# A change to a kernel

A Trainium2 kernel in Tile for eight cores. Each change is traced through the code before it is run; then its result is given, and at the end why.

## The inputs

From the reference program:

~~~python
D_MODEL = 2048
BATCH = 1
SEQ = 512
DEPTH = 1
GRID_W = 64
ROPE_THETA = 10000.0
RMS_EPS = 1e-6
Q_BLOCK = 128
N_HEADS_A = 8
N_KV_A = 2
HEAD_DIM_A = 128
GROUPS_A = N_HEADS_A // N_KV_A
N_HEADS_B = 8
Q_LORA = 512
KV_LORA = 512
NOPE_DIM_B = 128
ROPE_DIM_B = 64
V_DIM_B = 128
QK_DIM_B = NOPE_DIM_B + ROPE_DIM_B
D_FF = ((8 * D_MODEL // 3 + 255) // 256) * 256
PLE_DIM = 256
COL_SIZES = (
    N_HEADS_A * HEAD_DIM_A,
    N_KV_A * HEAD_DIM_A,
    N_KV_A * HEAD_DIM_A,
    Q_LORA,
    KV_LORA,
    ROPE_DIM_B,
    D_MODEL,
    D_MODEL,
)
IN_COLS = sum(COL_SIZES)
SPLITS = tuple(int(s) for s in np.cumsum(COL_SIZES)[:-1])
kernel_name = "hybrid_gqa_mla_gated_encoder_block"
_drawn_inputs = setup_float32
def setup_float32(seed: int = 0) -> dict:
    key = jax.random.key(0)
    ks = jax.random.split(key, 32)
    f32 = jnp.float32
    def w(k, shape, fan_in):
        return jax.random.normal(k, shape, f32) * (fan_in ** -0.5)
    def gain(k, n):
        return 1.0 + 0.02 * jax.random.normal(k, (DEPTH, n), f32)
    return {
        "x": jax.random.normal(ks[0], (BATCH, SEQ, D_MODEL), f32),
        "p": jax.random.normal(ks[1], (DEPTH, BATCH, SEQ, PLE_DIM), f32),
        "g_mix": gain(ks[2], D_MODEL),
        "w_in": w(ks[3], (DEPTH, D_MODEL, IN_COLS), D_MODEL),
        "q_norm_a": gain(ks[4], HEAD_DIM_A),
        "k_norm_a": gain(ks[5], HEAD_DIM_A),
        "q_a_norm": gain(ks[6], Q_LORA),
        "w_q_b": w(ks[7], (DEPTH, Q_LORA, N_HEADS_B * QK_DIM_B), Q_LORA),
        "kv_a_norm": gain(ks[8], KV_LORA),
        "w_kv_b": w(ks[9], (DEPTH, KV_LORA, N_HEADS_B * (NOPE_DIM_B + V_DIM_B)), KV_LORA),
        "w_a_out": w(ks[10], (DEPTH, N_HEADS_A * HEAD_DIM_A, D_MODEL), N_HEADS_A * HEAD_DIM_A),
        "w_b_out": w(ks[11], (DEPTH, N_HEADS_B * V_DIM_B, D_MODEL), N_HEADS_B * V_DIM_B),
        "w_o": w(ks[12], (DEPTH, D_MODEL, D_MODEL), D_MODEL),
        "g_ffn": gain(ks[13], D_MODEL),
        "w_gate_up": w(ks[14], (DEPTH, D_MODEL, 2 * D_FF), D_MODEL),
        "w_down": w(ks[15], (DEPTH, D_FF, D_MODEL), D_FF),
        "g_ple": gain(ks[16], D_MODEL),
        "w_ple_gate": w(ks[17], (DEPTH, D_MODEL, D_MODEL), D_MODEL),
        "w_ple_proj": w(ks[18], (DEPTH, PLE_DIM, D_MODEL), PLE_DIM),
        "g_ple_post": gain(ks[19], D_MODEL),
        "g_final": 1.0 + 0.02 * jax.random.normal(ks[20], (D_MODEL,), f32),
    }
def setup_float32(seed=0):
    import zlib
    import numpy as np
    out = dict(_drawn_inputs(seed))
    spreads = {}
    factors = {'g_mix': 8.0,
     'q_norm_a': 8.0,
     'k_norm_a': 8.0,
     'q_a_norm': 8.0,
     'kv_a_norm': 8.0,
     'g_ffn': 4.1,
     'g_ple': 64.0,
     'g_ple_post': 55.248,
     'g_final': 8.263}
    for name, (base, spread) in spreads.items():
        noise = np.random.default_rng([zlib.crc32(name.encode()), seed]).standard_normal(out[name].shape)
        drawn = base * np.exp(spread * noise) if base else spread * noise
        out[name] = __import__('jax').numpy.asarray(drawn.astype(out[name].dtype))
    for name, factor in factors.items():
        out[name] = (out[name] * factor).astype(out[name].dtype)
    return out
def setup_inputs():
    return {k: jnp.asarray(v).astype(jnp.bfloat16) for k, v in setup_float32(0).items()}
~~~

## The kernel

This version passes the check below.

~~~python
import numpy as np
import concourse.bass as bass
from concourse import mybir
from concourse.libnrt import PhysicalAddress, get_dma_mask_from_physical, logical_to_physical_core_id
F32 = mybir.dt.float32
BF = mybir.dt.bfloat16
F16 = mybir.dt.float16
FR = mybir.dt.float32r
ALU = mybir.AluOpType
ACT = mybir.ActivationFunctionType
AX = mybir.AxisListType
EPS = 1e-6
ALL = ("core_a", "core_b", "hbm")
def input_shard_spec():
    return {
        "w_q_b": (None, None, ALL),
        "w_kv_b": (None, None, ALL),
        "w_a_out": (None, None, ALL),
        "w_b_out": (None, None, ALL),
        "w_o": (None, None, ALL),
        "w_down": (None, None, ALL),
        "w_ple_gate": (None, None, ALL),
        "w_ple_proj": (None, None, ALL),
        "g_ffn": (None, ALL),
        "g_ple": (None, ALL),
        "g_ple_post": (None, ALL),
        "g_final": (ALL,),
    }
def rope_tables():
    row = np.repeat(np.arange(8, dtype=np.float32), 64)
    col = np.tile(np.arange(64, dtype=np.float32), 8)
    def cs(d):
        half = d // 2
        inv = (1.0 / (np.float32(10000.0) ** (np.arange(0, half, 2, dtype=np.float32) / half))).astype(np.float32)
        a = np.stack([row[:, None] * inv[None], col[:, None] * inv[None]], 1).astype(np.float32)
        return np.cos(a), np.sin(a)
    ca, sa = cs(128)
    cb, sn = cs(64)
    cbf = np.stack([cb, cb], 2).reshape(512, 64)
    sbf = np.stack([-sn, sn], 2).reshape(512, 64)
    t = np.concatenate([ca.reshape(512, 64), sa.reshape(512, 64), cbf, sbf], 1).astype(np.float32)
    return t.reshape(4, 128, 256).transpose(1, 0, 2).reshape(128, 1024).copy()
def kernel(tc, ins, outs):
    nc = tc.nc
    out = outs[0]
    G8 = [list(range(8))]
    V, A, T, P, SY = nc.vector, nc.scalar, nc.tensor, nc.gpsimd, nc.sync
    pid = nc.partition_id()
    rope_d = nc.inline_tensor(rope_tables(), name="rope_c")
    ET = mybir.EngineType
    sync_dep = lambda a, b, why: tc.add_manual_dep(
        a.ins, b.ins.name, mybir.DependencyInfo(mybir.DependencyClass.Sync, mybir.DependencyReason.DATA), reason=why
    )
    with (
        tc.sbuf_pool(name="main", bufs=1) as mp,
        tc.psum_pool(name="ps", bufs=8) as pp,
        tc.manual_schedule(engines={ET.PE, ET.Activation, ET.DVE, ET.Pool, ET.SP}),
    ):
        cnt = [0]
        wpool = [None]
        def sb(shape, dt, name, pool=None):
            return (pool or mp).tile(shape, dt, name=name)
        def wk(shape, dt, tag):
            cnt[0] += 1
            return wpool[0].tile(shape, dt, name=f"{tag}{cnt[0]}", tag=tag)
        def bank(shape, dt=F32):
            cnt[0] += 1
            return pp.tile(shape, dt, name=f"ps{cnt[0]}", tag="b")
        chain = []
        def load(dst, src, after=None, depth=2):
            i = SY.dma_start(dst, src)
            if len(chain) >= depth:
                sync_dep(i, chain[-depth], "load throttle")
            if after is not None:
                sync_dep(i, after, "load after exchange")
            chain.append(i)
            return i
        s1cm = tc.sbuf_pool(name="s1", bufs=1, side="right")
        s1 = s1cm.__enter__()
        w1cm = tc.sbuf_pool(name="w1", bufs=2, side="right")
        w1 = w1cm.__enter__()
        wpool[0] = w1
        s0cm = tc.sbuf_pool(name="s0", bufs=1)
        s0 = s0cm.__enter__()
        big = sb([128, 6 * 4096], F16, "big")
        off = [0]
        def carve(shape, dt):
            n = int(np.prod(shape[1:])) * mybir.dt.size(dt) // 2
            ap = big[:, off[0] : off[0] + n]
            off[0] += n
            assert off[0] <= 6 * 4096
            if dt != F16:
                ap = ap.bitcast(dt)
            return ap if len(shape) == 2 else ap.rearrange("p (a b) -> p a b", a=shape[1])
        wz = sb([128, 512], BF, "wz", s0)
        V.memset(wz[:], 0.0)
        actw = sb([128, 1], F32, "actw")
        xs = sb([128, 1024], BF, "xs", s0)
        xq = pid // 2
        xh = pid % 2
        identf = sb([128, 128], F32, "identf")
        grow = sb([16, 128], BF, "grow", s0)
        growl = sb([8, 128], BF, "growl", s0)
        rope = carve([128, 4, 256], F32)
        SY.dma_start(rope, rope_d[:, :].rearrange("p (t c) -> p t c", t=4))
        SY.dma_start(xs[:], ins["x"][0, bass.ds(xq * 128, 128), bass.ds(xh * 1024, 1024)])
        A.dma_start(grow[:], ins["g_mix"][0].rearrange("(a p) -> a p", p=128))
        A.dma_start(growl[0:4, :], ins["q_a_norm"][0].rearrange("(a p) -> a p", p=128))
        A.dma_start(growl[4:8, :], ins["kv_a_norm"][0].rearrange("(a p) -> a p", p=128))
        onesf = sb([128, 128], F32, "onesf")
        V.memset(onesf[:], 1.0)
        P.affine_select(identf[:], onesf[:], [[-1, 128]], ALU.is_equal, 0.0, base=0, channel_multiplier=1)
        A.activation(actw[:], wz[:, 0:1], ACT.Exp)
        gqk = sb([128, 2, 128], BF, "gqk", s1)
        warm = bank([128, 512])
        for _ in range(10):
            T.matmul(warm[:], wz[:, 0:128], wz[:], start=True, stop=True)
        win = ins["w_in"][0].rearrange("(k p) c -> p k c", p=128)
        wtq = sb([128, 16, 128], BF, "wtq", s0)
        wtk = sb([128, 16, 72], BF, "wtk", s0)
        wl = sb([128, 16, 128], BF, "wl", s0)
        wg = carve([128, 16, 512], BF)
        wgA = wg.rearrange("p (h k) c -> p h k c", h=2)
        winA = win.rearrange("p (h k) c -> p h k c", h=2)
        def load_wgA(q):
            return [(wgA[:, h, q * 4 : q * 4 + 4, 0:256], winA[:, h, q * 4 : q * 4 + 4, bass.ds(pid * 256 + 2624, 256)]) for h in range(2)]
        for d, src in load_wgA(0):
            SY.dma_start(d, src)
        wlA = wl[:].rearrange("p (h k) c -> p h k c", h=2)
        def load_wl(q):
            return [(wlA[:, h, q * 4 : q * 4 + 4, :], winA[:, h, q * 4 : q * 4 + 4, bass.ds(pid * 128 + 1536, 128)]) for h in range(2)]
        for d, src in load_wl(0):
            chain.append(SY.dma_start(d, src))
        xTp = [carve([128, 8, 256], F16) for _ in range(4)]
        xo = sb([128, 4, 256], BF, "xo")
        wq = sb([128, 4, 192], BF, "wq", s1)
        wkv = sb([128, 4, 256], BF, "wkv", s1)
        mhalf = sb([128, 16], F32, "mhalf")
        P.memset(mhalf[:], -0.5)
        grows = sb([128, 4, 256], BF, "grows")
        ringA = [sb([128, 4096], F16, f"ringA{h}") for h in range(2)]
        ringB = [sb([128, 4224], F16, "ringB0"), sb([128, 4608], F16, "ringB1")]
        rA = [ringA[q // 2][:, (q % 2) * 2048 : (q % 2) * 2048 + 2048].rearrange("p (s c) -> p s c", s=8) for q in range(4)]
        rB = [ringB[q // 2][:, (q % 2) * 2048 : (q % 2) * 2048 + 2048].rearrange("p (s c) -> p s c", s=8) for q in range(4)]
        lg = ringB[0][:].rearrange("p (s c) -> p s c", s=8)
        tmg = ringB[1][:].bitcast(F32).rearrange("p (s c) -> p s c", s=8)
        sst_shape = lambda i, q: (8, 2 if i == 2 else 1)
        sst = [[sb([128, *sst_shape(i, q)], F32, f"sst{i}{q}") for q in range(4)] for i in range(3)]
        sse_g = sb([128, 8, 4], F32, "sse_g")
        ssk_g = sb([128, 8, 4], F32, "ssk_g")
        actg = [[big[:, (h * 3 + g) * 4096 : (h * 3 + g + 1) * 4096].rearrange("p (s c) -> p s c", s=8) for g in range(3)] for h in range(2)]
        for q in range(4):
            V.memset(sst[2][q][:], 0.0)
        cc1 = tc.collective(
            replica_groups=G8,
            shared_outs=[sse_g[:], ringA[0][:], ringA[1][:], ringB[0][:], ringB[1][:]]
            + [a[:] for b in sst for a in b]
            + [ssk_g[:]]
            + [big[:, 6 * 4096 - 2 : 6 * 4096]],
            sems=48,
        )
        cc = cc1.__enter__()
        sems = list(cc.sems)
        def bcast(dst, src):
            s = sems.pop(0)
            if src.dtype == F16:
                dst, src = dst.bitcast(mybir.dt.uint16), src.bitcast(mybir.dt.uint16)
            inc = cc.remote_dma_broadcast_einops(dst, src, remote_sem=s, repeat="R p f -> S p R f")
            cc.wait_inc(s, inc, acquire=[dst])
        def send0(*pairs):
            s = sems.pop(0)
            for arm in tc.SwitchCoreId([ET.Pool], n=256):
                r = arm.logical % 8
                phys = [logical_to_physical_core_id(arm.logical - r + i, arm.node_id_4, trn_type="TRN2") for i in range(8)]
                masks = [get_dma_mask_from_physical(p, phys[0]) for p in phys]
                to = PhysicalAddress.from_phys(phys[0], node_id=arm.node_id_4)
                for dst, src in pairs:
                    cc.remote_dma(dst[:, r, :], src, remote_sem=s, pid=to.pnc, routing_id=to.rid, dma_engine_mask=masks[r])
                if r == 0:
                    cc.wait_inc(s, len(pairs) * sum(m.bit_count() for m in masks), acquire=[dst for dst, _ in pairs])
        onesr = sb([128, 128], FR, "onesr")
        V.tensor_copy(onesr[:], onesf[:])
        onesb = sb([128, 1], BF, "onesb")
        V.memset(onesb[:], 1.0)
        identb = sb([128, 128], BF, "identb")
        V.tensor_copy(identb[:], identf[:])
        ident = sb([128, 128], F16, "ident")
        V.tensor_copy(ident[:], identf[:])
        dg = sb([128, 4, 128], FR, "diag")
        def rstd(dst, ss, n, cols):
            P.tensor_scalar(dst, ss, 1.0 / n, EPS, op0=ALU.mult, op1=ALU.add)
            P.tensor_tensor(dst, dst, mhalf[:, 0:cols], op=ALU.pow)
        def row_diag(rcols, n):
            for t in range(n):
                V.tensor_scalar(dg[:, t, :], identf[:], rcols[:, t : t + 1], None, op0=ALU.mult)
        def row_bcast(dst, n):
            ps = bank([128, 512])
            T.matmul(ps[:, 0 : n * 128], onesr[:], dg[:, 0:n, :].rearrange("p t c -> p (t c)"), start=True, stop=True)
            A.copy(dst, ps[:, 0 : n * 128])
        gcol = sb([128, 24], F32, "gcol")
        glat = sb([128, 1], F32, "glat")
        gps = bank([128, 1024], BF)
        T.transpose(gps[:, 0:16], grow[:], identb[0:16, 0:16])
        V.tensor_copy(gcol[:, 0:16], gps[:, 0:16])
        ssx = sb([128, 4], F32, "ssx")
        tmq = sb([128, 4, 128], F32, "tmq", s1)
        tmo = sb([128, 4, 72], F32, "tmo", s1)
        sqa = sb([128, 256], F32, "sqa", s0)
        lps = bank([128, 512])
        gps01 = [bank([128, 512]) for _ in range(2)]
        gx = sb([128, 8], F32, "gx", s0)
        V.tensor_copy(gx[:], gcol[:, bass.ds(xh * 8, 8)])
        xsT = sb([128, 4, 256], F16, "xsT", s0)
        for j in range(4):
            ps = bank([128, 1024], BF)
            for i in range(2):
                T.transpose(ps[:, i * 128 : (i + 1) * 128], xs[:, (2 * j + i) * 128 : (2 * j + i + 1) * 128], identb[:])
            if j % 2 == 0:
                V.tensor_tensor(
                    xsT[:, j, :].rearrange("p (k c) -> p k c", k=2),
                    ps[:, 0:256].rearrange("p (k c) -> p k c", k=2),
                    gx[:, 2 * j : 2 * j + 2].unsqueeze(2).broadcast_to([128, 2, 128]),
                    op=ALU.mult,
                )
            else:
                for i in range(2):
                    ev = A.activation(xsT[:, j, i * 128 : (i + 1) * 128], ps[:, i * 128 : (i + 1) * 128], ACT.Copy, scale=gx[:, 2 * j + i : 2 * j + i + 1])
            bcast(xTp[j], xsT[:, j, :])
        for _ in range(12):
            T.matmul(warm[:], wz[:, 0:128], wz[:], start=True, stop=True)
        for d, src in load_wl(1):
            load(d, src, after=ev, depth=4)
        load(xo[:], ins["x"][0, :, bass.ds(pid * 256, 256)].rearrange("(t p) c -> p t c", p=128), depth=4)
        for i, n in enumerate(("q_norm_a", "k_norm_a")):
            SY.dma_start(gqk[:, i, :], ins[n][0:1, :].broadcast_to([128, 128]))
        load(wtk[:, :, 0:64], win[:, :, bass.ds(pid * 64 + 1024, 64)], depth=4)
        load(wtk[:, :, 64:72], win[:, :, bass.ds(pid * 8 + 2560, 8)], depth=4)
        for d, src in load_wgA(1):
            load(d, src, depth=4)
        wtqA = wtq[:].rearrange("p (h k) c -> p h k c", h=2)
        for h in range(2):
            load(wtqA[:, h], winA[:, h, :, bass.ds(pid * 128, 128)], depth=5)
        xTv = [x.rearrange("p (t h) (i c) -> p t h i c", t=4, i=2) for x in xTp]
        def xrhs(k):
            return xTv[(k % 8) // 2][:, :, k // 8, k % 2, :]
        def xtile(k, t):
            return xTv[(k % 8) // 2][:, t, k // 8, k % 2, :]
        ks = [h * 8 + 2 * j + i for j in range(4) for h in range(2) for i in range(2)]
        def lat_mm(p):
            for k in ks[p * 4 : p * 4 + 4]:
                T.matmul(lps[:], wl[:, k, :], xrhs(k), start=(k == ks[0]), stop=(k == ks[-1]))
        def gate_mm(ps, g, k0, n):
            for k in ks[k0 : k0 + n]:
                T.matmul(ps[:], wg[:, k, g * 128 : (g + 1) * 128], xrhs(k), start=(k == ks[0]), stop=(k == ks[-1]))
        lout = sb([128, 528], F16, "lout", s1)
        sqz = sb([128, 512], BF, "sqz", s1)
        for p in range(4):
            if p < 2:
                gate_mm(gps01[0], 0, p * 4, 4)
                gate_mm(gps01[1], 1, p * 4, 4)
            lat_mm(p)
            if p == 0:
                T.transpose(gps[:, 16:24], growl[:], identb[0:8, 0:8])
                V.tensor_copy(gcol[:, 16:24], gps[:, 16:24])
                V.tensor_copy(glat[:], gcol[:, bass.ds(pid + 16, 1)])
        for t in range(4):
            V.tensor_tensor_reduce(
                out=sqa[:], in0=xo[:, t, :], in1=xo[:, t, :], scale=1.0, scalar=0.0, op0=ALU.mult, op1=ALU.add,
                accum_out=lout[:, 520 + 2 * t : 522 + 2 * t].bitcast(F32),
            )
        A.activation(lout[:, 0:512], lps[:], ACT.Copy, scale=glat[:])
        A.activation(sqz[:], lps[:], ACT.Square)
        def gate_chunks(g, n=4):
            ps = [gps01[g] if g < 2 else None]
            def mk(k0):
                def f():
                    if k0 == 0:
                        ps[0] = bank([128, 512])
                    gate_mm(ps[0], g, k0, n)
                return f
            def ev():
                z = wk([128, 512], F16, "gz")
                V.tensor_tensor(z[:], ps[0][:], RX[:], op=ALU.mult)
                A.activation(sig[:, g, :], z[:], ACT.Tanh, scale=0.5)
            return [mk(k0) for k0 in range(0, 16, n)], ev
        g0, g0e = gate_chunks(0)
        g1, g1e = gate_chunks(1, 2)
        g2, g2e = gate_chunks(2, 2)
        g3, g3e = gate_chunks(3, 2)
        def tm_group(dst, w, copy):
            ps = bank([128, 512])
            n = dst.shape[2]
            for t in range(4):
                for k in range(16):
                    T.matmul(ps[:, t * n : t * n + n], xtile(k, t), w[:, k, :], start=(k == 0), stop=(k == 15))
            copy(dst, ps[:, 0 : 4 * n].rearrange("p (t c) -> p t c", t=4))
        gn = sb([128, 2, 128], BF, "gn", s1)
        rpA = rope[:, :, 0:64].rearrange("p t (h d) -> p t h d", h=2)
        rpAs = rope[:, :, 64:128].rearrange("p t (h d) -> p t h d", h=2)
        ctB = rope[:, :, 128:192]
        stB = rope[:, :, 192:256]
        v5 = lambda a: a.rearrange("p t (h x d) -> p t h x d", h=2, x=2)
        ctA = [carve([128, 4, 128], F32) for _ in range(2)]
        stA = [carve([128, 4, 128], F32) for _ in range(2)]
        def tables_a(i, xs_=(0, 1)):
            for x in xs_:
                for h in range(2):
                    o = h * 64 + x * 32
                    oo = h * 64 + (1 - x) * 32
                    V.tensor_tensor(ctA[i][:, :, o : o + 32], rpA[:, :, h, :], gqk[:, i, o : o + 32].unsqueeze(1).broadcast_to([128, 4, 32]), op=ALU.mult)
                    gsrc = gn if x == 0 else gqk
                    V.tensor_tensor(stA[i][:, :, o : o + 32], rpAs[:, :, h, :], gsrc[:, i, oo : oo + 32].unsqueeze(1).broadcast_to([128, 4, 32]), op=ALU.mult)
        rx = sb([128, 4], F32, "rx")
        rx2 = sb([128, 4], F32, "rx2")
        ssp = bank([128, 512])
        for t in range(4):
            T.matmul(ssp[:, t : t + 1], sqz[:, t * 128 : (t + 1) * 128], onesb[:], start=True, stop=True)
        ev = V.tensor_copy(lout[:, 512:520].bitcast(F32), ssp[:, 0:4])
        bcast(lg, lout[:])
        load(wq[:], ins["w_q_b"][0].rearrange("(k p) c -> p k c", p=128), after=ev, depth=5)
        tm_group(tmo[:], wtk, A.copy)
        for f in g0[2:]:
            f()
        ssko = sb([128, 4], F32, "ssko")
        ssjk = sb([128, 64], F32, "ssjk", s1)
        bcast(tmg, tmo[:].rearrange("p t c -> p (t c)"))
        sent = cc.last_trigger
        for t in range(4):
            ev = A.activation(ssjk[:], tmo[:, t, 0:64], ACT.Square, accum_out=ssko[:, t : t + 1])
            if t == 0:
                load(wkv[:], ins["w_kv_b"][0].rearrange("(k p) c -> p k c", p=128), after=ev, depth=4)
        bcast(ssk_g[:], ssko[:])
        V.tensor_scalar(gn[:], gqk[:], -1.0, None, op0=ALU.mult)
        tables_a(1)
        tables_a(0)
        psq = bank([128, 512])
        for h in range(2):
            for t in range(4):
                for k in range(h * 8, h * 8 + 8):
                    T.matmul(psq[:, t * 128 : t * 128 + 128], xtile(k, t), wtq[:, k, :], start=(k == 0 and t == 0), stop=(k == 15 and t == 3))
        A.copy(tmq[:], psq[:].rearrange("p (t c) -> p t c", t=4))
        ssl = sb([128, 2, 4], F32, "ssl")
        ssv = lg[:, :, 512:520].bitcast(F32).rearrange("p (a s) t -> p a t s", a=2)
        rl = sb([128, 2, 4], F32, "rl")
        sB = sb([128, 4], F32, "sB")
        nsB = sb([128, 4], F32, "nsB")
        rl8 = rl[:].rearrange("p a t -> p (a t)")
        rxi = []
        def rx_chain():
            rxi.append(V.tensor_reduce(ssx[:], lg[:, :, 520:528].bitcast(F32).rearrange("p s t -> p t s"), axis=AX.X, op=ALU.add))
            V.tensor_reduce(ssl[:], ssv, axis=AX.X, op=ALU.add)
            rstd(rx[:], ssx[:], 2048, 4)
            P.tensor_tensor(rx2[:], rx[:], rx[:], op=ALU.mult)
            row_diag(rx, 4)
        def rl_chain():
            P.tensor_tensor(rl[:], ssl[:], rx2[:].unsqueeze(1).broadcast_to([128, 2, 4]), op=ALU.mult)
            rstd(rl8, rl8, 512, 8)
            P.tensor_tensor(rl[:], rl[:], rx[:].unsqueeze(1).broadcast_to([128, 2, 4]), op=ALU.mult)
            P.tensor_scalar(sB[:], rl[:, 0, :], 192.0**-0.5, None, op0=ALU.mult)
            P.tensor_scalar(nsB[:], rl[:, 0, :], -(192.0**-0.5), None, op0=ALU.mult)
        s0cm.__exit__(None, None, None)
        wgucm = tc.sbuf_pool(name="wgup", bufs=1)
        wgup = wgucm.__enter__()
        m1cm = tc.sbuf_pool(name="m1", bufs=1, reuse_waits="tile")
        m1 = m1cm.__enter__()
        wmcm = tc.sbuf_pool(name="wm", bufs=2, reuse_waits="tile")
        wm = wmcm.__enter__()
        wgu = [sb([128, 2, 16, 256], BF, f"wgu{i}", wgup) for i in range(2)]
        wpp = sb([128, 2, 256], BF, "wpp", m1)
        wa = sb([128, 8, 256], BF, "wa", m1)
        wb = sb([128, 8, 256], BF, "wb", m1)
        wo = sb([128, 16, 256], BF, "wo", m1)
        sig = sb([128, 4, 512], F16, "sig", m1)
        pin = sb([128, 4, 256], BF, "pin", s1)
        rx_chain()
        for q in range(2):
            for h in range(2):
                load(wgA[:, h, q * 4 : q * 4 + 4, 256:512], winA[:, h, q * 4 : q * 4 + 4, bass.ds(pid * 256 + 4672, 256)], after=rxi[0], depth=6)
        load(pin[:], ins["p"][0, 0].rearrange("(t p) c -> p t c", p=128), depth=4)
        load(wpp[:], ins["w_ple_proj"][0].rearrange("(k p) c -> p k c", p=128), depth=4)
        for i, n in enumerate(("g_ffn", "g_ple", "g_ple_post")):
            SY.dma_start(grows[:, i, :], ins[n][0:1, :].broadcast_to([128, 256]))
        SY.dma_start(grows[:, 3, :], ins["g_final"].rearrange("(o c) -> o c", o=1).broadcast_to([128, 256]))
        load(wa[:], ins["w_a_out"][0].rearrange("(k p) c -> p k c", p=128), depth=4)
        load(wb[:], ins["w_b_out"][0].rearrange("(k p) c -> p k c", p=128), depth=4)
        wov = ins["w_o"][0].rearrange("(k p) c -> p k c", p=128)
        for q in range(2):
            load(wo[:, q * 8 : q * 8 + 8, :], wov[:, q * 8 : q * 8 + 8, :], depth=4)
        wguv = ins["w_gate_up"][0].rearrange("(k p) c -> p k c", p=128)
        def load_gu(j, i, depth, after=None, qs=(0, 1)):
            for q in qs:
                load(wgu[j][:, i, q * 8 : q * 8 + 8, :], wguv[:, q * 8 : q * 8 + 8, bass.ds(pid * 704 + (i * 5632 + j * 256), 256)], depth=depth, after=after)
        load_gu(0, 0, 4)
        load_gu(0, 1, 4)
        load_gu(1, 0, 2)
        RX = sb([128, 512], F32, "RX", s1)
        def do_rope(E, dst, src, ct, st, t1, t2):
            E.tensor_tensor(t1, src, ct, op=ALU.mult)
            for x in range(2):
                E.tensor_tensor(v5(t2)[:, :, :, x, :], v5(src)[:, :, :, 1 - x, :], v5(st)[:, :, :, x, :], op=ALU.mult)
            E.tensor_tensor(dst, t1, t2, op=ALU.add)
        def transpose4(dst, src, d):
            ps = bank([128, 1024], F16)
            for t in range(4):
                T.transpose(ps[0:d, t * 128 : (t + 1) * 128], src[:, t, :], ident[:])
            A.copy(dst, ps[0:d, 0:512])
        def scale_chain(dst, ss, n):
            P.tensor_tensor(dst, ss, rx2[:], op=ALU.mult)
            rstd(dst, dst, n, 4)
            P.tensor_tensor(dst, dst, rx[:], op=ALU.mult)
        rp1 = carve([128, 4, 128], F32)
        rp2 = carve([128, 4, 128], F32)
        qr = sb([128, 4, 128], F16, "qr", s1)
        ssq = sb([128, 4], F32, "ssq")
        junk = sb([128, 128], F32, "junk", s1)
        for t in range(4):
            A.activation(junk[:], tmq[:, t, :], ACT.Square, accum_out=ssq[:, t : t + 1])
        sA = sb([128, 4], F32, "sA")
        nsA = sb([128, 4], F32, "nsA")
        rl_chain()
        do_rope(V, qr[:], tmq[:], ctA[0], stA[0], rp1, rp2)
        qTA = sb([128, 512], F16, "qTA", s1)
        kTA = sb([128, 512], F16, "kTA", s1)
        kpT = sb([64, 512], F16, "kpT", s1)
        qnT = sb([128, 512], F16, "qnT", s1)
        qpe = sb([128, 4, 64], F32, "qpe", s1)
        qpr = sb([128, 4, 64], F16, "qpr", s1)
        qpT = sb([64, 512], F16, "qpT", s1)
        kvB = sb([128, 4, 256], F16, "kvB", s1)
        knB = kvB[:, :, 0:128]
        vB = kvB[:, :, 128:256]
        knT = sb([128, 512], F16, "knT", s1)
        pr1 = sb([128, 4, 64], F32, "pr1", s1)
        pr2 = sb([128, 4, 64], F32, "pr2", s1)
        ps = bank([128, 4, 128])
        for t in range(4):
            for k in range(4):
                T.matmul(ps[:, t, 0:64], lg[:, k, t * 128 : (t + 1) * 128], wq[:, k, 128:192], start=(k == 0), stop=(k == 3))
        psq = ps
        ps = bank([128, 512])
        for k in range(4):
            T.matmul(ps[:], wq[:, k, 0:128], lg[:, k, 0:512], start=(k == 0), stop=(k == 3))
        A.copy(qnT[:], ps[:])
        for f in g1[4:7]:
            f()
        transpose4(qTA[:], qr, 128)
        tg = tmg.rearrange("p s (t c) -> p s t c", t=4)
        g4 = pid // 4
        kA = sb([128, 4, 128], F32, "kA", s1)
        kvps = {}
        def kv_proj(t2):
            ps = bank([128, 2, 256])
            for t in range(2):
                tt = t2 * 2 + t
                for k in range(4):
                    T.matmul(ps[:, t, :], lg[:, 4 + k, tt * 128 : (tt + 1) * 128], wkv[:, k, :], start=(k == 0), stop=(k == 3))
            kvps[t2] = ps
        def kv_ev(t2):
            ps = kvps[t2]
            for t in range(2):
                tt = t2 * 2 + t
                A.activation(kvB[:, tt, :], ps[:, t, :], ACT.Copy, scale=rl[:, 1, tt : tt + 1])
        kv_proj(0)
        kv_ev(0)
        g1[7]()
        kv_proj(1)
        ssk = sb([128, 4], F32, "ssk")
        rk = sb([128, 4], F32, "rk")
        V.tensor_copy(kA[:].rearrange("p t (s c) -> p t s c", s=2), tg[:, bass.ds(g4 * 2, 2), :, 0:64].rearrange("p s t c -> p t s c"))
        V.tensor_reduce(ssk[:], ssk_g[:, bass.ds(g4 * 2, 2), :].rearrange("p s t -> p t s"), axis=AX.X, op=ALU.add)
        scale_chain(rk[:], ssk[:], 128)
        scale_chain(sA[:], ssq[:], 128)
        P.tensor_scalar(nsA[:], sA[:], -(128.0**-0.5), None, op0=ALU.mult)
        P.tensor_scalar(sA[:], sA[:], 128.0**-0.5, None, op0=ALU.mult)
        kr = sb([128, 4, 128], F16, "kr", s1)
        krr = sb([128, 4, 64], F32, "krr", s1)
        kpr = sb([128, 4, 64], F16, "kpr", s1)
        vA = sb([128, 4, 128], F16, "vA", s1)
        do_rope(V, kA[:], kA[:], ctA[1], stA[1], rp1, rp2)
        V.tensor_tensor(kr[:], kA[:], rk[:].unsqueeze(2).broadcast_to([128, 4, 128]), op=ALU.mult)
        V.tensor_copy(qpe[:], psq[:, :, 0:64])
        do_rope(P, qpr[:], qpe[:], ctB, stB, pr1[:], pr2[:])
        P.tensor_copy(krr[:].rearrange("p t (s c) -> p t s c", s=8), tg[:, :, :, 64:72].rearrange("p s t c -> p t s c"))
        do_rope(P, krr[:], krr[:], ctB, stB, pr1[:], pr2[:])
        P.tensor_tensor(kpr[:], krr[:], rx[:].unsqueeze(2).broadcast_to([128, 4, 64]), op=ALU.mult)
        transpose4(kTA[:], kr, 128)
        kv_ev(1)
        oout = [sb([128, 2, 128], F16, f"oout{q}", m1) for q in range(4)]
        units = [(0, 0), (0, 1), (0, 2), (0, 3), (1, 0), (1, 1), (1, 2), (1, 3)]
        st = [dict() for _ in units]
        pes = [sb([128, 512], F16, f"pe{i}", s1) for i in range(4)]
        ums = sb([128, 8], F32, "ums")
        unb = sb([128, 8], F32, "unb")
        urs = sb([128, 8], F32, "urs")
        def u_score(i):
            hd, qt = units[i]
            q0 = qt * 128
            ps = st[i]["ps"] = bank([128, 512])
            if hd == 0:
                T.matmul(ps[:], qTA[:, q0 : q0 + 128], kTA[:], start=True, stop=True)
            else:
                T.matmul(ps[:], qnT[:, q0 : q0 + 128], knT[:], start=True, stop=False)
                T.matmul(ps[:], qpT[:, q0 : q0 + 128], kpT[:], start=False, stop=True)
        def u_exp(i):
            hd, qt = units[i]
            s_, ns_ = (sA, nsA) if hd == 0 else (sB, nsB)
            ps, c = st[i]["ps"], slice(i, i + 1)
            V.reduce_max(ums[:, c], ps[:], axis=AX.X)
            V.tensor_tensor(unb[:, c], ums[:, c], ns_[:, qt : qt + 1], op=ALU.mult)
            A.activation(pes[i % 4][:], ps[:], ACT.Exp, bias=unb[:, c], scale=s_[:, qt : qt + 1], accum_out=urs[:, c])
        def u_dq(i):
            rc = wk([128, 1], F32, "rc")
            V.reciprocal(rc[:], urs[:, i : i + 1])
            dq = st[i]["dq"] = wk([128, 128], F16, "dq")
            V.tensor_scalar(dq[:], ident[:], rc[:], None, op0=ALU.mult)
        def u_transpose(i):
            dq = st[i]["dq"]
            ps = st[i]["pt_ps"] = bank([128, 4, 128])
            for k in range(4):
                T.matmul(ps[:, k, :], pes[i % 4][:, k * 128 : (k + 1) * 128], dq[:], start=True, stop=True)
        def u_ptcopy(i):
            pt = st[i]["pt"] = wk([128, 4, 128], F16, "pt")
            (V.tensor_copy if i in (1, 2, 7) else A.copy)(pt[:], st[i]["pt_ps"][:])
        def u_pv(i):
            hd, qt = units[i]
            po = bank([128, 512])
            v = vA if hd == 0 else vB
            for k in range(4):
                T.matmul(po[:, 0:128], v[:, k, :], st[i]["pt"][:, k, :], start=(k == 0), stop=(k == 3))
            A.copy(oout[qt][:, hd, :], po[:, 0:128])
            if hd == 1:
                bcast(rA[qt], oout[qt][:].rearrange("p h c -> p (h c)"))
        pT = sb([128, 2, 512], BF, "pT", s1)
        eg = sb([128, 4, 256], F32, "eg")
        esq = sb([128, 256], BF, "esq", s1)
        sse = sb([128, 4], F32, "sse")
        eps_ = []
        def e_transpose():
            for c in range(2):
                ps = bank([128, 1024], BF)
                for t in range(4):
                    T.transpose(ps[:, t * 128 : (t + 1) * 128], pin[:, t, c * 128 : (c + 1) * 128], identb[:])
                eps_.append(ps)
        def e_copy():
            for c in range(2):
                V.tensor_copy(pT[:, c, :], eps_[c][:, 0:512])
        epj = []
        def e_proj():
            for t in range(4):
                if t % 2 == 0:
                    epj.append(bank([128, 512]))
                for k in range(2):
                    T.matmul(epj[-1][:, (t % 2) * 256 : (t % 2) * 256 + 256], pT[:, k, t * 128 : (t + 1) * 128], wpp[:, k, :], start=(k == 0), stop=(k == 1))
        def e_ev():
            for t in range(4):
                ps = epj[t // 2][:, (t % 2) * 256 : (t % 2) * 256 + 256]
                A.activation(esq[:], ps, ACT.Square, accum_out=sse[:, t : t + 1])
                V.tensor_tensor(eg[:, t, :], ps, grows[:, 2, :], op=ALU.mult)
        g2[0]()
        u_score(0)
        u_score(1)
        g2[1]()
        u_exp(0)
        u_exp(1)
        for s in range(2):
            V.tensor_tensor(vA[:, :, s * 64 : s * 64 + 64], tg[:, bass.ds(g4 * 2 + (4 + s), 1), :, 0:64].rearrange("p s t c -> p (s t) c"), rx[:].unsqueeze(2).broadcast_to([128, 4, 64]), op=ALU.mult)
        g2[2]()
        u_score(2)
        u_dq(0)
        g2[3]()
        u_transpose(0)
        u_ptcopy(0)
        u_exp(2)
        u_score(3)
        u_dq(1)
        u_exp(3)
        g2[4]()
        g2[5]()
        u_transpose(1)
        u_ptcopy(1)
        u_dq(2)
        u_pv(0)
        transpose4(knT[:], knB, 128)
        transpose4(kpT[:], kpr, 64)
        transpose4(qpT[:], qpr, 64)
        g2[6]()
        g2[7]()
        u_transpose(2)
        u_ptcopy(2)
        row_bcast(RX[:], 4)
        u_pv(1)
        g0e()
        fillers = {2: g3[0:2], 3: g3[2:4], 4: g3[4:6], 5: [e_transpose, g3[6], g3[7]]}
        for i in range(2, 6):
            u_score(i + 2)
            if i > 2:
                u_transpose(i)
                u_ptcopy(i)
            u_dq(i + 1)
            u_exp(i + 2)
            for f in fillers[i]:
                f()
            if i < 4:
                (g1e, g2e)[i - 2]()
            u_pv(i)
            if i == 5:
                e_copy()
        u_transpose(6)
        u_dq(7)
        u_transpose(7)
        u_ptcopy(6)
        u_ptcopy(7)
        e_proj()
        u_pv(6)
        u_pv(7)
        load_gu(1, 1, 2, cc.last_trigger, (0,))
        g3e()
        e_ev()
        wpool[0] = wm
        mout = [sb([128, 2, 128], F16, f"mout{q}", m1) for q in range(4)]
        h1 = sb([128, 4, 256], F32, "h1")
        hout = [sb([128, 256], F16, f"hout{q}") for q in range(4)]
        ssc = sb([128, 12], F32, "ssc")
        def merge(q):
            tok = slice(q * 128, q * 128 + 128)
            ps = bank([128, 2, 2, 128])
            for c in range(2):
                for i, w in enumerate((wa, wb)):
                    for r in range(8):
                        T.matmul(ps[:, c, i, :], w[:, r, c * 128 : (c + 1) * 128], rA[q][:, r, i * 128 : i * 128 + 128], start=(r == 0), stop=(r == 7))
            u1 = wk([128, 2, 128], F32, "mu1")
            V.scalar_tensor_tensor(u1[:], sig[:, 0:2, tok], 1.0, ps[:, :, 0, :], op0=ALU.add, op1=ALU.mult)
            u2 = wk([128, 2, 128], F32, "mu2")
            V.scalar_tensor_tensor(u2[:], sig[:, 2:4, tok], 1.0, ps[:, :, 1, :], op0=ALU.add, op1=ALU.mult)
            V.tensor_tensor(mout[q][:], u1[:], u2[:], op=ALU.add)
            bcast(rB[q], mout[q][:].rearrange("p c t -> p (c t)"))
        def send_h(stage, q, h, grow_i, ring):
            col = stage * 4 + q
            hg = wk([128, 256], F16, "hg")
            V.tensor_tensor(hg[:], h, grows[:, grow_i, :], op=ALU.mult)
            jk = wk([128, 256], BF, "hsq")
            A.activation(jk[:], h, ACT.Square, accum_out=ssc[:, col : col + 1])
            def pe():
                ps = bank([128, 1024], F16)
                for c in range(2):
                    T.transpose(ps[:, c * 128 : (c + 1) * 128], hg[:, c * 128 : (c + 1) * 128], ident[:])
                bcast(sst[stage][q][:], ssc[:, col : col + 1])
                V.tensor_copy(hout[q][:], ps[:, 0:256])
                bcast(ring, hout[q][:])
            return pe
        def wo_mm(q, mid=None):
            ps = bank([128, 512])
            for k in range(16):
                T.matmul(ps[:, 0:256], rB[q][:, k // 2, (k % 2) * 128 : (k % 2) * 128 + 128], wo[:, k, :], start=(k == 0), stop=(k == 15))
                if k == 9 and mid:
                    mid()
            V.scalar_tensor_tensor(h1[:, q, :], ps[:, 0:256], 0.5, xo[:, q, :], op0=ALU.mult, op1=ALU.add)
            return send_h(0, q, h1[:, q, :], 0, rA[q])
        nss = sb([128, 12], F32, "nss")
        nrr = sb([128, 12], F32, "nrr")
        nj = sb([128, 16], F32, "nj")
        def norm_ss(stage, q, m=1.0):
            col = stage * 4 + q
            w = sst_shape(stage, q)[1] * 8
            V.tensor_tensor_reduce(
                out=nj[:, 0:w], in0=sst[stage][q][:].rearrange("p s o -> p (s o)"), in1=onesf[:, 0:w], scale=m / 2048, scalar=m * EPS,
                op0=ALU.mult, op1=ALU.add, accum_out=nss[:, col : col + 1],
            )
        def norm_pow(stage, q, n=1):
            col = stage * 4 + q
            P.tensor_tensor(nrr[:, col : col + n], nss[:, col : col + n], mhalf[:, 0:n], op=ALU.pow)
        merge(0)
        merge(1)
        merge(2)
        bcast(sse_g[:], sse[:])
        merge(3)
        w1cm.__exit__(None, None, None)
        s1cm.__exit__(None, None, None)
        s2cm = tc.sbuf_pool(name="s2", bufs=1, side="right", reuse_waits="tile")
        s2 = s2cm.__enter__()
        wgu2 = sb([128, 16, 384], BF, "wgu2", s2)
        wdn = sb([128, 8, 5, 256], BF, "wdn", s2)
        wdn5 = sb([128, 4, 256], BF, "wdn5", s2)
        pe = wo_mm(0)
        pe = wo_mm(1, pe)
        pe = wo_mm(2, pe)
        pe = wo_mm(3, pe)
        norm_ss(0, 0)
        norm_ss(0, 1)
        norm_pow(0, 0, 2)
        row_diag(nrr[:, 0:2], 2)
        sset = sb([128, 4], F32, "sset")
        re = sb([128, 4], F32, "re")
        aout = [[None] * 3 for h in range(2)]
        def gu_w(j, i, k):
            if j < 4:
                return wgu[j // 2][:, i, k, (j % 2) * 128 : (j % 2) * 128 + 128]
            return wgu2[:, k, i * 128 : i * 128 + 128]
        def up_mm(hf, j, mid=None):
            hg = ringA[hf][:].rearrange("p (q s c) -> p q s c", q=2, s=8)
            ps = bank([128, 2, 2, 128])
            for i in range(2 if j < 5 else 1):
                for k in range(16):
                    w = gu_w(j, i, k) if j < 5 else wgu2[:, k, 256:384]
                    T.matmul(ps[:, i, :, :], w, hg[:, :, k // 2, (k % 2) * 128 : (k % 2) * 128 + 128], start=(k == 0), stop=(k == 15))
                    if mid and i == 0 and k == 9:
                        mid()
            return ps
        def up_ev(hf, j, ps, R):
            if j % 2 == 0:
                aout[hf][j // 2] = wk([128, 2, 256], F16, "aout")
            ao = aout[hf][j // 2]
            gu = wk([128, 2, 256], F32, "gu")
            if j < 5:
                n = 128
                V.tensor_tensor(gu[:], ps[:].rearrange("p i q t -> p i (q t)"), R[:].unsqueeze(1).broadcast_to([128, 2, 256]), op=ALU.mult)
            else:
                n = 64
                V.memset(ao[64:128, 1, :], 0.0)
                A.copy(gu[0:64, 1, :], ps[64:128, 0, :, :].rearrange("p q t -> p (q t)"))
                V.tensor_tensor(gu[0:64, 0, :], ps[0:64, 0, :, :].rearrange("p q t -> p (q t)"), R[0:64, :], op=ALU.mult)
                V.tensor_tensor(gu[0:64, 1, :], gu[0:64, 1, :], R[0:64, :], op=ALU.mult)
            th = wk([128, 256], F32, "th")
            A.activation(th[0:n], gu[0:n, 0, :], ACT.Tanh, scale=0.5)
            sg = wk([128, 256], F32, "sg")
            V.scalar_tensor_tensor(sg[0:n], th[0:n], 1.0, gu[0:n, 0, :], op0=ALU.add, op1=ALU.mult)
            V.tensor_tensor(ao[0:n, j % 2, :], sg[0:n], gu[0:n, 1, :], op=ALU.mult)
            if j % 2 == 1:
                bcast(actg[hf][j // 2], ao[:].rearrange("p j c -> p (j c)"))
        def pack5(hf):
            v = actg[hf][2].rearrange("p (i two) c -> p i two c", two=2)
            V.tensor_copy(v[64:128, :, 0, 256:512], v[0:64, :, 1, 256:512])
        R1 = [sb([128, 256], F32, f"R1{i}", s2) for i in range(2)]
        ps00 = up_mm(0, 0, pe)
        sent = cc.last_trigger
        row_bcast(R1[0][:], 2)
        load_gu(1, 1, 2, sent, (1,))
        for i in range(2):
            load(wgu2[:, :, i * 128 : i * 128 + 128], wguv[:, :, bass.ds(pid * 704 + (i * 5632 + 512), 128)], after=sent)
        for i in range(2):
            load(wgu2[:, :, 256 + i * 64 : 320 + i * 64], wguv[:, :, bass.ds(pid * 704 + (i * 5632 + 640), 64)])
        wdv = ins["w_down"][0].rearrange("(r f) c -> r f c", r=8)
        for r in range(8):
            load(wdn[:, r, :, :], wdv[r, 0:640].rearrange("(j p) c -> p j c", p=128))
        wd2 = wdv.rearrange("(i two) f c -> two f i c", two=2)
        for o in range(2):
            load(wdn5[o * 64 : o * 64 + 64, :, :], wd2[o, 640:704, :, :])
        wmcm.__exit__(None, None, None)
        m1cm.__exit__(None, None, None)
        s3cm = tc.sbuf_pool(name="s3", bufs=1)
        s3 = s3cm.__enter__()
        w2cm = tc.sbuf_pool(name="w2", bufs=2)
        w2 = w2cm.__enter__()
        wpool[0] = w2
        for hf in range(2):
            for j in range(6):
                ps = ps00 if hf == 0 and j == 0 else up_mm(hf, j)
                if hf == 1 and j == 0:
                    row_bcast(R1[1][:], 2)
                up_ev(hf, j, ps, R1[hf])
                if hf == 0 and j == 1:
                    norm_ss(0, 2)
                    norm_ss(0, 3)
                    norm_pow(0, 2, 2)
                if hf == 0 and j == 2:
                    row_diag(nrr[:, 2:4], 2)
                    V.tensor_reduce(sset[:], sse_g[:].rearrange("p s t -> p t s"), axis=AX.X, op=ALU.add)
                    rstd(re[:], sset[:], 2048, 4)
                    V.tensor_scalar(re[:], re[:], 0.5, None, op0=ALU.mult)
                if hf == 1 and j == 1:
                    pack5(0)
        wpg = sb([128, 16, 256], BF, "wpg", s3)
        load(wpg[:], ins["w_ple_gate"][0].rearrange("(k p) c -> p k c", p=128))
        h2 = sb([128, 4, 256], F32, "h2", s3)
        fout = [sb([128, 256], F16, f"fout{q}", s3) for q in range(4)]
        eg2 = sb([128, 4, 256], F16, "eg2", s3)
        wsum = sb([128, 4, 256], F16, "wsum", s3)
        for t in range(4):
            V.tensor_scalar(eg2[:, t, :], eg[:, t, :], re[:, t : t + 1], None, op0=ALU.mult)
        def ffn_down(q, mid=None):
            hf, t0 = q // 2, (q % 2) * 128
            ps = bank([128, 512])
            for j in range(5):
                for r in range(8):
                    o = (j % 2) * 256 + t0
                    T.matmul(ps[:, 0:256], actg[hf][j // 2][:, r, o : o + 128], wdn[:, r, j, :], start=(j == 0 and r == 0), stop=False)
                if j == 1 and mid:
                    mid()
            for i in range(4):
                T.matmul(ps[:, 0:256], actg[hf][2][:, 2 * i, 256 + t0 : 256 + t0 + 128], wdn5[:, i, :], start=False, stop=(i == 3))
            V.scalar_tensor_tensor(h2[:, q, :], ps[:, 0:256], 0.5, h1[:, q, :], op0=ALU.mult, op1=ALU.add)
            pe = send_h(1, q, h2[:, q, :], 1, rB[q])
            V.tensor_tensor(wsum[:, q, :], h2[:, q, :], eg2[:, q, :], op=ALU.add)
            return pe
        def ple_half(q, c):
            ps = bank([128, 512])
            for k in range(16):
                T.matmul(ps[:, 0:128], rB[q][:, k // 2, (k % 2) * 128 : (k % 2) * 128 + 128], wpg[:, k, c * 128 : c * 128 + 128], start=(k == 0), stop=(k == 15))
            return ps
        s3q = [sb([128, 2], F32, f"s3q{q}", s3) for q in range(4)]
        h3s = [sb([128, 256], F16, f"h3s{q}", s3) for q in range(4)]
        def ple_ev_half(q, c, ps, h3):
            x = slice(c * 128, c * 128 + 128)
            th = wk([128, 128], F16, "thh")
            A.activation(th[:], ps[:, 0:128], ACT.Tanh, scale=nrr[:, 4 + q : 5 + q])
            u = wk([128, 128], F16, "uh")
            V.tensor_tensor(u[:], th[:], eg2[:, q, x], op=ALU.mult)
            V.tensor_tensor(h3[:, x], u[:], wsum[:, q, x], op=ALU.add)
            V.tensor_tensor(fout[q][:, x], h3[:, x], grows[:, 3, x], op=ALU.mult)
            def sq():
                jk = wk([128, 128], F32, "hsqh")
                if c == 1:
                    A.activation(jk[:], h3[:, x], ACT.Square, accum_out=s3q[q][:, c : c + 1])
                else:
                    V.tensor_tensor_reduce(out=jk[:], in0=h3[:, x], in1=h3[:, x], scale=1.0, scalar=0.0, op0=ALU.mult, op1=ALU.add, accum_out=s3q[q][:, c : c + 1])
            return sq
        sqs = {}
        def ple_a(q, mid=None):
            ps = ple_half(q, 0)
            if mid:
                mid()
            sqs[q] = ple_ev_half(q, 0, ps, h3s[q])
        def ple_b(q, then=None):
            if q == 3:
                sqs[q]()
            sq = ple_ev_half(q, 1, ple_half(q, 1), h3s[q])
            if then:
                then()
            if q < 3:
                sqs[q]()
            sq()
            send0((rA[q], fout[q][:]), (sst[2][q][:], s3q[q][:]))
        def half_r(q):
            norm_ss(1, q, 4.0)
            norm_pow(1, q)
        def final_norm(q):
            norm_ss(2, q)
            norm_pow(2, q)
        fo = [big[:, q * 2048 : q * 2048 + 2048].bitcast(BF).rearrange("p (r c) -> p r c", r=8) for q in range(4)]
        def final(q, r0, r1, on_act=False):
            d, x, r = fo[q][:, r0:r1, :], rA[q][:, r0:r1, :], nrr[:, 8 + q : 9 + q]
            if on_act:
                A.activation(d, x, ACT.Copy, scale=r)
            else:
                V.tensor_scalar(d, x, r, None, op0=ALU.mult)
            SY.dma_start(out[0, q * 128 : q * 128 + 128, r0 * 256 : r1 * 256], d.rearrange("p r c -> p (r c)"))
        pe = ffn_down(0)
        for q in range(1, 4):
            pe = ffn_down(q, pe)
            if q == 1:
                pack5(1)
            if q == 2:
                half_r(0)
        half_r(1)
        ple_a(0, pe)
        ple_b(0)
        half_r(2)
        half_r(3)
        ple_a(1)
        ple_b(1)
        final_norm(0)
        ple_a(2)
        ple_b(2, lambda: final(0, 0, 3, on_act=True))
        final(0, 3, 8)
        norm_ss(2, 1)
        norm_pow(2, 1)
        ple_a(3)
        ple_b(3, lambda: final(1, 0, 2, on_act=True))
        final(1, 2, 8)
        final_norm(2)
        final(2, 0, 5)
        final(2, 5, 8, on_act=True)
        final_norm(3)
        final(3, 0, 3)
        final(3, 6, 8, on_act=True)
        final(3, 3, 6)
        cc1.__exit__(None, None, None)
        w2cm.__exit__(None, None, None)
        s3cm.__exit__(None, None, None)
        s2cm.__exit__(None, None, None)
        wgucm.__exit__(None, None, None)
~~~

## The check

Each version is built for the chip and then run in the instruction-level simulator with its race detector on. The run must end, and the outputs must be finite and agree with the reference within bounds. A version can fail by a data race, a semaphore race, a deadlock, NaN or inf, wrong values, a read of memory that it has not written, or a refusal by the build. The simulator fills memory that was never written with NaN and refuses most reads of bytes that still belong to an earlier tile. Tile gives a tile its slot at its first write; tiles of one tag take their slots in the order in which the code first writes them, while other ready work may be reordered; a deadlock over slots is found when the kernel is built. The race detector takes semaphore waits and drains, with what follows from them, as order. Queue order serves between TensorE's matmuls and transposes, except in the row-tile case below; on another engine it does not order a compute instruction's write after an earlier compute instruction's read, whatever the distance. It also counts as data races, when nothing orders them, two engines on one PSUM bank and 32-partition quadrant, reads included; two matmuls from different row tiles of one tiling mode into one bank and quadrant; and two Pool instructions in which different Q7 cores both read or both write the same 16 partitions, the cores being counted from each operand's start partition. A wait on an engine's compute instruction covers its earlier compute instructions. Most reads of SBUF or PSUM bytes last written under another tensor's name are refused, padding included.

## Change 1, to the kernel above

~~~diff
--- before.py
+++ after.py
@@ -230,13 +230,12 @@
             T.matmul(warm[:], wz[:, 0:128], wz[:], start=True, stop=True)
         for d, src in load_wl(1):
             load(d, src, after=ev, depth=4)
-        load(xo[:], ins["x"][0, :, bass.ds(pid * 256, 256)].rearrange("(t p) c -> p t c", p=128), depth=4)
+        for d, src in load_wgA(1):
+            load(d, src, depth=4)
         for i, n in enumerate(("q_norm_a", "k_norm_a")):
             SY.dma_start(gqk[:, i, :], ins[n][0:1, :].broadcast_to([128, 128]))
         load(wtk[:, :, 0:64], win[:, :, bass.ds(pid * 64 + 1024, 64)], depth=4)
         load(wtk[:, :, 64:72], win[:, :, bass.ds(pid * 8 + 2560, 8)], depth=4)
-        for d, src in load_wgA(1):
-            load(d, src, depth=4)
         wtqA = wtq[:].rearrange("p (h k) c -> p h k c", h=2)
         for h in range(2):
             load(wtqA[:, h], winA[:, h, :, bass.ds(pid * 128, 128)], depth=5)
@@ -254,6 +253,13 @@
                 T.matmul(ps[:], wg[:, k, g * 128 : (g + 1) * 128], xrhs(k), start=(k == ks[0]), stop=(k == ks[-1]))
         lout = sb([128, 528], F16, "lout", s1)
         sqz = sb([128, 512], BF, "sqz", s1)
+        sxj = sb([128, 1024], BF, "sxj", s0)
+        sx1 = sb([128, 1], F32, "sx1", s0)
+        sx4 = sb([128, 4], F32, "sx4", s0)
+        V.memset(sx4[:], 0.0)
+        A.activation(sxj[:], xs[:], ACT.Square, accum_out=sx1[:])
+        V.tensor_copy(sx4[:, bass.ds(xq, 1)], sx1[:])
+        V.tensor_copy(lout[:, 520:528].bitcast(F32), sx4[:])
         for p in range(4):
             if p < 2:
                 gate_mm(gps01[0], 0, p * 4, 4)
@@ -263,13 +269,8 @@
                 T.transpose(gps[:, 16:24], growl[:], identb[0:8, 0:8])
                 V.tensor_copy(gcol[:, 16:24], gps[:, 16:24])
                 V.tensor_copy(glat[:], gcol[:, bass.ds(pid + 16, 1)])
-        for t in range(4):
-            V.tensor_tensor_reduce(
-                out=sqa[:], in0=xo[:, t, :], in1=xo[:, t, :], scale=1.0, scalar=0.0, op0=ALU.mult, op1=ALU.add,
-                accum_out=lout[:, 520 + 2 * t : 522 + 2 * t].bitcast(F32),
-            )
+        A.activation(sqz[:], lps[:], ACT.Square)
         A.activation(lout[:, 0:512], lps[:], ACT.Copy, scale=glat[:])
-        A.activation(sqz[:], lps[:], ACT.Square)
         def gate_chunks(g, n=4):
             ps = [gps01[g] if g < 2 else None]
             def mk(k0):
@@ -312,15 +313,15 @@
                     V.tensor_tensor(stA[i][:, :, o : o + 32], rpAs[:, :, h, :], gsrc[:, i, oo : oo + 32].unsqueeze(1).broadcast_to([128, 4, 32]), op=ALU.mult)
         rx = sb([128, 4], F32, "rx")
         rx2 = sb([128, 4], F32, "rx2")
+        g0[2]()
         ssp = bank([128, 512])
         for t in range(4):
             T.matmul(ssp[:, t : t + 1], sqz[:, t * 128 : (t + 1) * 128], onesb[:], start=True, stop=True)
         ev = V.tensor_copy(lout[:, 512:520].bitcast(F32), ssp[:, 0:4])
         bcast(lg, lout[:])
         load(wq[:], ins["w_q_b"][0].rearrange("(k p) c -> p k c", p=128), after=ev, depth=5)
+        g0[3]()
         tm_group(tmo[:], wtk, A.copy)
-        for f in g0[2:]:
-            f()
         ssko = sb([128, 4], F32, "ssko")
         ssjk = sb([128, 64], F32, "ssjk", s1)
         bcast(tmg, tmo[:].rearrange("p t c -> p (t c)"))
@@ -339,6 +340,8 @@
                 for k in range(h * 8, h * 8 + 8):
                     T.matmul(psq[:, t * 128 : t * 128 + 128], xtile(k, t), wtq[:, k, :], start=(k == 0 and t == 0), stop=(k == 15 and t == 3))
         A.copy(tmq[:], psq[:].rearrange("p (t c) -> p t c", t=4))
+        g1[4]()
+        g1[5]()
         ssl = sb([128, 2, 4], F32, "ssl")
         ssv = lg[:, :, 512:520].bitcast(F32).rearrange("p (a s) t -> p a t s", a=2)
         rl = sb([128, 2, 4], F32, "rl")
@@ -376,6 +379,7 @@
         for q in range(2):
             for h in range(2):
                 load(wgA[:, h, q * 4 : q * 4 + 4, 256:512], winA[:, h, q * 4 : q * 4 + 4, bass.ds(pid * 256 + 4672, 256)], after=rxi[0], depth=6)
+        load(xo[:], ins["x"][0, :, bass.ds(pid * 256, 256)].rearrange("(t p) c -> p t c", p=128), depth=6)
         load(pin[:], ins["p"][0, 0].rearrange("(t p) c -> p t c", p=128), depth=4)
         load(wpp[:], ins["w_ple_proj"][0].rearrange("(k p) c -> p k c", p=128), depth=4)
         for i, n in enumerate(("g_ffn", "g_ple", "g_ple_post")):
@@ -441,8 +445,7 @@
         for k in range(4):
             T.matmul(ps[:], wq[:, k, 0:128], lg[:, k, 0:512], start=(k == 0), stop=(k == 3))
         A.copy(qnT[:], ps[:])
-        for f in g1[4:7]:
-            f()
+        g1[6]()
         transpose4(qTA[:], qr, 128)
         tg = tmg.rearrange("p s (t c) -> p s t c", t=4)
         g4 = pid // 4
@@ -460,10 +463,9 @@
             for t in range(2):
                 tt = t2 * 2 + t
                 A.activation(kvB[:, tt, :], ps[:, t, :], ACT.Copy, scale=rl[:, 1, tt : tt + 1])
+        g1[7]()
         kv_proj(0)
         kv_ev(0)
-        g1[7]()
-        kv_proj(1)
         ssk = sb([128, 4], F32, "ssk")
         rk = sb([128, 4], F32, "rk")
         V.tensor_copy(kA[:].rearrange("p t (s c) -> p t s c", s=2), tg[:, bass.ds(g4 * 2, 2), :, 0:64].rearrange("p s t c -> p t s c"))
@@ -484,6 +486,7 @@
         do_rope(P, krr[:], krr[:], ctB, stB, pr1[:], pr2[:])
         P.tensor_tensor(kpr[:], krr[:], rx[:].unsqueeze(2).broadcast_to([128, 4, 64]), op=ALU.mult)
         transpose4(kTA[:], kr, 128)
+        kv_proj(1)
         kv_ev(1)
         oout = [sb([128, 2, 128], F16, f"oout{q}", m1) for q in range(4)]
         units = [(0, 0), (0, 1), (0, 2), (0, 3), (1, 0), (1, 1), (1, 2), (1, 3)]
~~~

### Trace

1. Hunks, in order.
 - Loads: the `xo` load leaves its early place. `load_wgA(1)` moves ahead of the `gqk` and `wtk` loads.
 - New s0 tiles `sxj` (2048 B), `sx1`, `sx4`. A Square of `xs` with accumulator goes to `sx1`, then to column `xq` of `sx4`, then to `lout[:, 520:528]`.
 - The four `tensor_tensor_reduce` over `xo` go. Square into `sqz` and Copy into `lout[:, 0:512]` swap on ScalarE.
 - `g0[2]` moves before `ssp`, and `g0[3]` before `tm_group`.
 - `g1[4]`, `g1[5]` move to after `psq`.
 - The `xo` load is placed after the second `wgA` loads, depth 6.
 - `g1[6]` stays, `g1[7]` moves before `kv_proj(0)`, and `kv_proj(1)` goes after `transpose4(kTA)`.

2. Is the sum of squares still the full row sum? Before, core s held columns s*256..+255 for all four token blocks, and `rx_chain` summed `lg[:, :, 520:528]` over s. Now core pid holds `xs` = tokens xq*128..+127, columns xh*1024..+1023.
 - pid 0: xq=0, xh=0. `sx4` column 0 gets the first half-row, columns 1..3 hold 0.
 - pid 1: column 0 gets the second half-row.
 - pid 5: xq=2, xh=1, column 2. pid 7: column 3, second half.
 Over s, column t collects exactly cores 2t and 2t+1, 2048 columns in all. Partition p is token t*128+p, as `rx[:, t]` expects. `rstd(rx[:], ssx[:], 2048, 4)` therefore receives the same quantity, taken from the same bf16 `x`.

3. Are the new operands legal and written first? `xs` is filled by its SP DMA under that name and is never overwritten. `sx1` is an fp32 accumulator with a bf16 main output, the same form as `esq`/`sse`. `sx4` is wholly zeroed by `V.memset(sx4[:], 0.0)`, then one column is overwritten at `bass.ds(xq, 1)`, with xq at most 3 in a width of 4. The destination has a register-held offset in the free dimension, fp32 and 4-byte stepped, so alignment holds. The last copy has `[128, 4]` on both sides: fp16 columns 520..527 are 16 bytes at byte 1040, a multiple of 4.

4. Is the chain memset, dynamic copy, copy out ordered on VectorE? The Trainium skill's page on VectorE says the DRAIN does not make a same-engine read-after-write safe. All of these are accesses to named tiles, so Tile's tracking puts semaphores on the write-after-write and read-after-write pairs. No hand-made wait was removed with the old reduces. `bcast(lg, lout[:])` reads all of `lout`: 0:512 from ScalarE, 512:520 and 520:528 from VectorE, together all 528 columns. No gap is left.

5. Do ScalarE and VectorE wait on each other in a circle? VectorE's copy of `sx1` waits for the Square of `xs`, which comes before the `lps` work on ScalarE. `glat` follows that copy on VectorE and waits for TensorE's `growl` transpose at p==0. ScalarE's Copy with `scale=glat` comes after both. Each wait points backwards in program order. The swap of Square and Copy on `lps` is two reads on one engine with disjoint destinations.

6. Load queue. `chain` holds wl0a, wl0b, wl1a, wl1b; `wgA(1)` trips depend on wl0a and wl0b, the two `wtk` loads on wl1a and wl1b. The `wq` load waits for `ev`, the `lout[:, 512:520]` copy, which needs `ssp`, which on TensorE now follows `g0[2]`. `g0[2]` takes ks[8..11] = 4, 5, 12, 13, which are among the tiles that `load_wgA(1)` brings. That load sits on SP before `wq`, so there is no cycle.

7. `xo` moved: who reads it now? The old reduces are gone, and the only remaining reader is `wo_mm`, `xo[:, q, :]`. The new load comes after loads tied to `rxi[0]`, well before `wo_mm(0)`. It needs the VectorE reduce over `lg`, which needs nothing from `xo`. It is the first write of a main-pool tile that no exchange touches. That closes it.

8. Gate accumulations. g0 runs ks[0:8] in the loop, then `g0[2]` (8..11) and `g0[3]` (12..15, stop). g1 with n=2: 0..7 in the loop, then [4] 8,9; [5] 10,11; [6] 12,13; [7] 14,15, stop. Every chunk is called once. `k0 == 0` is never reached for these two, so no fresh bank replaces `gps01`. Each group keeps its own bank; the interleaved `ssp`, `psq`, `kv_proj` groups are in other banks, so no `first_mm` clears them. `g0e` and `g1e` remain later than both stops.

9. Slots of tag "b". First-write order changes only in that the kTA transpose bank now precedes the second `kvps` bank. At that point the possible holders are gps01[0], gps01[1], `psq` (until the `qpe` copy), the qnT, qTA, kv0 and kTA banks: 7, and kv1 makes 8. The next one, `g2[0]`, needs a release; the qnT, qTA and kv0 readers are all earlier ScalarE instructions that need neither g2 nor kv1. Pressure before kTA is lower than it was. No slot cycle.

10. `kv_proj(1)` after `transpose4(kTA)`: TensorE waits there for `kr`, made from `kA` and `rk`, which come from `tmg`, `ssk_g` and Pool chains. None reads `kvB`. `kv_ev(1)` still follows the kTA copy on ScalarE. `knB` and `vB` are first read at `transpose4(knT)` and at unit 4, both later.

11. Could a peer overwrite `lg` while the delayed `kv_proj(1)` still reads it? `lg` lies in ringB0, first rewritten by `bcast(rB[0], ...)` in a peer's `merge(0)`; the slots that `kv_proj(1)` reads are reached first by `bcast(rB[1], ...)` in its later `merge(1)`. That peer needs this core's `rA[0]`, sent after `u_pv(4)`. TensorE's `kv_proj(1)` precedes `u_pv(4)`, and the Trainium skill's TensorE page states that matmuls finish in program order. The copy and send of `oout[0]` therefore cover it.

12. Space. s0 grows by about 2.1 KiB to roughly 19 KiB; it closes before `wgup` (32 KiB), m1 and wm open on that side, so the later peak exceeds it. `wgu` loads wait for s0's users, all of them earlier work. `sqa` is left declared and never written; how the builder treats an untouched tile is not shown.

13. Weighing: no step ends in a fault. The riskiest new access is the dynamic column write into `sx4`, closed by the full `V.memset(sx4[:], 0.0)` and the bound xq ≤ 3. The delayed read of `lg` is closed by TensorE order before `u_pv(4)`. What remains is builder behaviour over `sqa` and the register-offset output. The version is expected to pass.

Verdict before the run: it passes the check (chance of passing: 86 in 100).

### Result

The version passed the check.

## Why change 1 passed

A near version read memory that it had not written, or went out of bounds:

~~~text
concourse.bass_interp.WorkerFailure: Worker process crashed during simulation: 5 (exit code 1), 6 (exit code 1), 7 (exit code 1), 8 (exit code 1)
Worker 5 raised RuntimeError: Attempt to read data for sbuf tensor lout_258 (id: 53) accessed memory that's partially uninitialized
(The other workers' errors are in this exception's `raised`, and on stderr.)
~~~

From that version to this one (the hunks that bear on the fault; 9 others are left out):

~~~diff
--- before.py
+++ after.py
@@ -255,4 +254,11 @@
         lout = sb([128, 528], F16, "lout", s1)
         sqz = sb([128, 512], BF, "sqz", s1)
+        sxj = sb([128, 1024], BF, "sxj", s0)
+        sx1 = sb([128, 1], F32, "sx1", s0)
+        sx4 = sb([128, 4], F32, "sx4", s0)
+        V.memset(sx4[:], 0.0)
+        A.activation(sxj[:], xs[:], ACT.Square, accum_out=sx1[:])
+        V.tensor_copy(sx4[:, bass.ds(xq, 1)], sx1[:])
+        V.tensor_copy(lout[:, 520:528].bitcast(F32), sx4[:])
         for p in range(4):
             if p < 2:
~~~

The place where it could most easily have broken is columns 520 to 527 of `lout`. The change removes the four `tensor_tensor_reduce` calls whose `accum_out=lout[:, 520 + 2 * t : 522 + 2 * t]` were their only writers, while `bcast(lg, lout[:])` still sends all 528 columns. What keeps it right is `V.tensor_copy(lout[:, 520:528].bitcast(F32), sx4[:])`. Its own source is whole because `V.memset(sx4[:], 0.0)` runs before the single-column write at `bass.ds(xq, 1)`.

The near version shows what that prevents. The hunk printed adds the `sx4` chain and removes no reduce. With the four reduces in place those columns would have been written, so the message implies that it had neither writer. Its message names `lout_258` as "partially uninitialized". The message names no reader; the broadcast is the likely one, since nothing else reads those columns of `lout`. The rule, that a read of bytes never written can fail a version, comes from the check and the message.

The values hold too: column t of `sx4` is nonzero only on cores 2t and 2t+1, each with half of the 2048 columns of token block t. The sum over s in `rx_chain` is therefore the full row sum. The new load of `xo` still precedes its only remaining reader, `wo_mm`.

On a chip. No chip run of this version is shown, and a pass in the simulator leaves that open.

The trace in hindsight. Step 4 decided it: it added up the writers of `lout` before the broadcast, 512 + 8 + 8 = 528 columns, "No gap is left", which is exactly the gap the near version had. Step 2 closed the values, with two half-rows per token block. The recount of steps 6, 8, 9 and 12 (chunk indices, load chain, eight banks, s0 at about 18.8 KiB) agrees with the code. 

Step 12 left open how the builder treats the untouched `sqa`, and step 13 the register-offset write into `sx4`; the pass settles that the builder and the simulator accept both.

To carry over. When a change removes instructions that filled part of a tile as a side output, such as `accum_out` into a slice of a send buffer, list the writers of every column that the later whole-tile send reads. If the replacement writes one column at a runtime index, check that the others are set first.
